# A change to a kernel

A Trainium2 kernel in raw Bass. Each change is traced through the code before it is run; then its result is given, and at the end why.

## The inputs

From the reference program:

~~~python
D_MODEL = 2048
BATCH = 1
SEQ = 256
DEPTH = 1
HEAD_DIM = 128
N_HEADS_SB = 8
N_HEADS_MOBA = 8
W_SB = N_HEADS_SB * HEAD_DIM
W_MOBA = N_HEADS_MOBA * HEAD_DIM
W_MIX = W_SB + W_MOBA
SB_BLOCK = 128
MOBA_BLOCK = 256
MOBA_TOP_K = 3
MOBA_Q_CHUNK = 16
ROPE_DIM = HEAD_DIM // 4
ROPE_THETA = 500000.0
N_MEM = 256
N_HEADS_X = 4
W_X = N_HEADS_X * HEAD_DIM
D_FF = ((8 * D_MODEL + 3 * 256 - 1) // (3 * 256)) * 256
EPS = 1e-6
ATTN_SCALE = HEAD_DIM ** -0.5
kernel_name = "hybrid_stickbreak_moba_memxattn_swiglu"
_drawn_inputs = setup_inputs
def setup_inputs(seed: int = 0) -> dict:
    key = jax.random.key(seed)
    ks = jax.random.split(key, 16)
    def w(k, fan_in, fan_out):
        return jax.random.normal(k, (fan_in, fan_out), jnp.float32) * fan_in ** -0.5
    def gain(k, n):
        return 1.0 + 0.01 * jax.random.normal(k, (n,), jnp.float32)
    x = jax.random.normal(ks[0], (BATCH, SEQ, D_MODEL), jnp.float32)
    mem = jax.random.normal(ks[1], (BATCH, N_MEM, D_MODEL), jnp.float32)
    offset = jax.random.randint(ks[2], (BATCH, 1), 0, 4096, dtype=jnp.int32)
    positions = offset + jnp.arange(SEQ, dtype=jnp.int32)[None, :]
    return {
        "x": x,
        "mem": mem,
        "positions": positions,
        "g_mix": gain(ks[3], D_MODEL),
        "w_in": w(ks[4], D_MODEL, 3 * W_SB + 3 * W_MOBA),
        "g_out_sb": gain(ks[5], W_SB),
        "g_out_moba": gain(ks[6], W_MOBA),
        "w_out": w(ks[7], W_MIX, D_MODEL),
        "g_xattn": gain(ks[8], D_MODEL),
        "g_mem": gain(ks[9], D_MODEL),
        "w_xq": w(ks[10], D_MODEL, W_X),
        "w_xkv": w(ks[11], D_MODEL, 2 * W_X),
        "w_xo": w(ks[12], W_X, D_MODEL),
        "g_ffn": gain(ks[13], D_MODEL),
        "w_gate_up": w(ks[14], D_MODEL, 2 * D_FF),
        "w_down": w(ks[15], D_FF, D_MODEL),
        "g_final": gain(jax.random.fold_in(key, 99), D_MODEL),
    }
def setup_inputs(seed=0):
    import zlib
    import numpy as np
    out = dict(_drawn_inputs(seed))
    spreads = {}
    factors = {'g_mix': 5.329,
     'g_out_sb': 8.0,
     'g_out_moba': 8.0,
     'g_xattn': 8.0,
     'g_mem': 8.0,
     'g_ffn': 8.0,
     'g_final': 5.694}
    for name, (base, spread) in spreads.items():
        noise = np.random.default_rng([zlib.crc32(name.encode()), seed]).standard_normal(out[name].shape)
        drawn = base * np.exp(spread * noise) if base else spread * noise
        out[name] = __import__('jax').numpy.asarray(drawn.astype(out[name].dtype))
    for name, factor in factors.items():
        out[name] = (out[name] * factor).astype(out[name].dtype)
    return out
~~~

## The kernel

This version passes the check below. Parts that the changes do not touch are left out, as marked.

~~~python
from contextlib import ExitStack
import numpy as np
import concourse.bass as bass
from concourse import mybir
from concourse.alu_op_type import AluOpType as ALU
F32 = mybir.dt.float32
F32R = mybir.dt.float32r
I32 = mybir.dt.int32
ACT = mybir.ActivationFunctionType
AX = mybir.AxisListType
P = 128
D = 2048
S = 256
HALVES = S // P
N_MEM = 256
HD = 128
W_GROUP = 512
HEADS = W_GROUP // HD
N_SB, N_MB = 8, 8
W_SB, W_MB = N_SB * HD, N_MB * HD
ROPE = HD // 4
RHALF = ROPE // 2
# ... lines 23 to 25 left out
SCALE = HD ** -0.5
MASKED = -1e30
KT = D // P
PIECE = 1024
# ... lines 30 to 36 stand in the diff
XP = W_GROUP * W_GROUP // P // PIECE
MIX_STEP = 7 * CP
P_WOUT = GROUPS * MIX_STEP
P_XQ = P_WOUT + TG * CP
P_XO = P_XQ + CP
P_GATE0 = P_XO + TG * XP
P_FFN = P_GATE0 + CP
# ... lines 44 to 52 stand in the diff
T_H = T_XO + TG
T_END = T_H + FC
SPLIT_X, SPLIT_MEM, SPLIT_O, SPLIT_WOUT, SPLIT_XO = (TG * n for n in range(5))
NORM_X, NORM_MEM, NORM_HEADS = 0, 1, 2
NORM_Q = NORM_HEADS + 2 * GROUPS
# ... lines 58 to 61 left out
G_MIX, G_MEM, G_X, G_FFN = 0, KT, 2 * KT, 3 * KT
G_O = 4 * KT
G_ROWS = G_O + KT
TRIG_STEPS = (2.0 ** 20, 2.0 ** 10, 1.0)
def split_two_pi():
    hi, lo = 6.283185307179586, 2.4492935982947064e-16
    parts, rest = [], hi
# ... lines 69 to 73 left out
    return parts + [rest + lo]
class Chain:
    def __init__(self, engine, done, base=0):
        self.engine, self.done, self.base, self.n = engine, done, base, 0
    def __call__(self, instruction):
        self.n += 1
        instruction.then_inc(self.done, 1)
        self.engine.wait_ge(self.done, self.base + self.n)
    def at(self, base):
        self.base, self.n = base, 0
def build(nc, x, mem, positions, g_mix, w_in, g_out_sb, g_out_moba, w_out, g_xattn, g_mem,
          w_xq, w_xkv, w_xo, g_ffn, w_gate_up, w_down, g_final, out):
    place = [(nc.sbuf_base + 31) // 32 * 32]
    def sb(name, shape, dtype=F32, at=None):
        size = 4 * int(np.prod(shape[1:]))
        size = (size + 31) // 32 * 32
        if at is None:
            at = place[0]
            place[0] += size
            assert place[0] <= nc.sbuf_usable_end, (name, place[0])
        return nc.alloc_sbuf_tensor_at(name, shape, dtype, offset=at)
    x_tok = sb("x_tok", [P, HALVES, D])
# ... lines 96 to 101 left out
    t0_hi = sb("t0_hi", [P, KT, S], F32R)
    t0_lo = sb("t0_lo", [P, KT, S], F32R)
# ... lines 104 to 107 left out
    qT = sb("qT", [P, 2, HEADS, S])
    kT = sb("kT", [P, 2, HEADS, S])
# ... lines 110 to 115 left out
    s_a = sb("s_a", [P, 2, W_GROUP])
    s_b = sb("s_b", [P, 2, W_GROUP])
    s_c = sb("s_c", [P, 2, W_GROUP])
    ident = sb("ident", [P, P])
    neg_tri = sb("neg_tri", [P, P])
    neg_one = sb("neg_one", [P, P])
    causal = sb("causal", [P, 3 * P])
    past_one = sb("past_one", [P, 2 * P])
    ident_r = sb("ident_r", [P, P], F32R)
    not_past = sb("not_past", [P, 2 * P], F32R)
    g_rows = sb("g_rows", [G_ROWS, P])
    g_col = sb("g_col", [P, G_ROWS])
    pos_i = sb("pos_i", [P, HALVES], I32)
# ... lines 129 to 150 left out
    wide = s_a[:, :, :].rearrange("p a b -> p (a b)")
    with ExitStack() as ctx:
        psum = ctx.enter_context(nc.psum_tensor("psum", [P, 8, 512], F32))
        def pair(n):
            return psum[:, 2 * n:2 * n + 2, :]
        def down_bank(hf, c):
            return psum[:, (2 * (c // 2) if hf == 0 else 6 - 2 * (c // 2)) + c % 2, :]
        def sem(name):
# ... lines 159 to 164 stand in the diff
        raw_landed = [sem(f"raw_landed{s}") for s in range(SLOTS)]
# ... lines 166 to 171 stand in the diff
        t_done = sem("t_done")
        t_hi_ready = sem("t_hi_ready")
        t_out = sem("t_out")
# ... lines 175 to 204 left out
        final_ready = sem("final_ready")
        out_written = sem("out_written")
        act_step = sem("act_step")
# ... lines 208 to 213 stand in the diff
                sp.wait_ge(lo_ready, n + 1)
                dst = w_raw[:, s, :]
                if len(src.shape) == 3:
                    dst = dst.rearrange("p (t c) -> p t c", t=src.shape[1])
                sp.dma_start(dst, src).then_inc(raw_landed[s], 16)
            def load_chunk(n, w, col, pieces=CP):
                for j in range(pieces):
                    rows = w[2 * j * P:(2 * j + 2) * P, bass.ds(col, W_GROUP)]
                    load(n + j, j % SLOTS, rows.rearrange("(t p) c -> p t c", p=P))
            for c in range(TG):
                cols = slice(c * W_GROUP, (c + 1) * W_GROUP)
                sp.dma_start(x_tok[:, :, cols], x[0, :, cols].rearrange("(h p) c -> p h c", p=P)) \
                    .then_inc(x_landed[c], 16)
            with sp.Fori(0, GROUPS) as i:
                for c in range(6):
                    load_chunk(MIX_STEP * i + c * CP, w_in, W_GROUP * i + c * W_SB)
# ... lines 230 to 232 left out
            for e, (h, half) in enumerate(XQ_PIECES):
                rows = w_xq[half * D // 2:(half + 1) * D // 2, h * HD:(h + 1) * HD]
                load(P_XQ + e, e % SLOTS, rows.rearrange("(t p) c -> p t c", p=P))
            for e, (c, half) in enumerate(XO_PIECES):
                rows = w_xo[2 * half * P:(2 * half + 2) * P, c * W_GROUP:(c + 1) * W_GROUP]
                load(P_XO + e, e % SLOTS, rows.rearrange("(t p) c -> p t c", p=P))
# ... lines 239 to 243 left out
            with sp.Fori(0, FK // SLOTS) as i:
                for j in range(DOWN_STEP):
                    rows = w_down[bass.ds(SLOTS * P * i + (j // 2) * P, P),
                                  (j % 2) * PIECE:(j % 2 + 1) * PIECE]
                    load(P_DOWN + DOWN_STEP * i + j, j % SLOTS, rows)
            for hf in range(HALVES):
                for q in range(2):
                    sp.wait_ge(final_ready, 2 * hf + q + 1)
                    sp.dma_start(out[0, hf * P:(hf + 1) * P, q * PIECE:(q + 1) * PIECE],
                                 x_tok[:, hf, q * PIECE:(q + 1) * PIECE]).then_inc(out_written, 16)
            sp.wait_ge(out_written, 16 * 2 * HALVES)
# ... lines 255 to 270 stand in the diff
            pool.affine_select(out=diag, in_=diag, compare_op=ALU.is_ge, fill=MASKED,
                               base=0, pattern=[[0, 2], [-1, P]], channel_multiplier=1)
            keys = [t[:, 0:2 * P].rearrange("p (b t) -> p b t", b=2)
                    for t in (past_one, s_a[:, 0, :], not_past)]
            for src, dst, fill in ((keys[0], keys[0], 0.0), (keys[1], keys[2], MASKED)):
                ins = pool.affine_select(out=dst, in_=src, compare_op=ALU.is_ge, fill=fill,
                                         base=-1, pattern=[[0, 2], [1, P]], channel_multiplier=-1)
            chain(ins)
            pool.tensor_copy(ident_r[:, :], ident[:, :]).then_inc(consts_ready, 1)
            pool.wait_ge(pos_landed, 16)
            chain(pool.tensor_copy(pos_f[:, :], pos_i[:, :]))
# ... lines 282 to 284 left out
            chain(ins)
            magic = 1.5 * 2.0 ** 23
            for scale in TRIG_STEPS:
                chain(pool.tensor_scalar(turns[:, :], ang[:, :], 1.0 / (2 * np.pi * scale), None,
                                         ALU.mult))
                chain(pool.tensor_scalar(turns[:, :], turns[:, :], magic, None, ALU.add))
                chain(pool.tensor_scalar(turns[:, :], turns[:, :], -magic, None, ALU.add))
                for part in split_two_pi():
                    chain(pool.tensor_scalar(cos_arg[:, :], turns[:, :], part * scale, None,
                                             ALU.mult))
                    chain(pool.tensor_tensor(ang[:, :], ang[:, :], cos_arg[:, :], ALU.subtract))
            below_pi = 3.1415925
            chain(pool.tensor_scalar(ang[:, :], ang[:, :], below_pi, None, ALU.min))
            chain(pool.tensor_scalar(ang[:, :], ang[:, :], -below_pi, None, ALU.max))
            pool.tensor_scalar(cos_arg[:, :], ang[:, :], 0.0, None, ALU.max)
            chain(pool.tensor_scalar(turns[:, :], ang[:, :], 0.0, None, ALU.min))
            chain(pool.tensor_tensor(cos_arg[:, :], cos_arg[:, :], turns[:, :], ALU.subtract))
# ... lines 302 to 304 left out
            def rotate(which):
                v = qk_tok[:, which, :, :].rearrange("p h (n d) -> p h n d", n=HEADS)
                x1, x2 = v[:, :, :, 0:RHALF], v[:, :, :, RHALF:ROPE]
                shape = [P, HALVES, HEADS, RHALF]
                cos, sin = (t[:, :, :].unsqueeze(2).to_broadcast(shape) for t in (cos_t, sin_t))
# ... lines 310 to 313 left out
                chain(pool.tensor_tensor(r[3], x1, sin, ALU.mult))
# ... lines 315 to 317 left out
            start = chain.n
            with pool.Fori(0, GROUPS) as i:
                chain.at(start + steps * i)
                for h in range(HEADS):
                    pool.wait_ge(sp_ready, HEADS * i + h + 1)
                    pool.tensor_tensor(s_a[:, h % 2, 0:2 * P], s_a[:, h % 2, 0:2 * P],
                                       past_one[:, :], ALU.mult).then_inc(sp_masked, 1)
# ... lines 325 to 329 left out
        def _(act):
            chain = Chain(act, act_step)
            def hi(n, s):
                act.wait_ge(raw_landed[s], 4 * n + (16 - 4 * s))
                act.wait_ge(piece_used, n + 1)
                act.copy(w_hi[:, s, :], w_raw[:, s, :]).then_inc(hi_ready, 1)
            def turned_hi(t, dst, tile0, gain0, banks):
                act.wait_ge(t_done, t + 1)
                for b in range(2):
                    for kk in (2 * b, 2 * b + 1):
                        ins = act.activation(dst[:, tile0 + kk, :],
                                             banks[:, b, (kk % 2) * S:(kk % 2 + 1) * S], ACT.Copy,
                                             scale=g_col[:, gain0 + kk:gain0 + kk + 1])
                    ins.then_inc(t_hi_ready, 1)
            def evacuate(n_end, banks, dst, rstd):
                act.wait_ge(piece_used, n_end + SLOTS)
                for hf in range(HALVES):
                    ins = act.activation(dst[:, hf, :], banks[:, hf, :], ACT.Copy,
                                         scale=rstd[:, hf:hf + 1])
                ins.then_inc(evac, 1)
            def inverse_root(norm, cols):
                act.wait_ge(ms_ready, norm + 1)
                chain(act.activation(ln_ms[:, 0:cols], ms[:, 0:cols], ACT.Ln))
                act.activation(rs[:, 0:cols], ln_ms[:, 0:cols], ACT.Exp, scale=-0.5) \
                    .then_inc(root_ready, 1)
            def square_heads(group):
                act.wait_ge(heads_done, group + 1)
                for hf in range(HALVES):
                    ins = act.activation(s_a[:, hf, :], pair(3)[:, hf, :], ACT.Square)
                ins.then_inc(ssq_ready, 1)
            def exponentials(n, h, last, scales=None):
                act.wait_ge(max_ready, n + 1)
                b = h % 2
                for hf, cols in ((0, slice(0, last)), (1, slice(last, 512 if last == S else 3 * P))):
                    ins = act.activation(s_b[:, b, cols], s_a[:, b, cols], ACT.Exp,
                                         bias=negmax[:, b, hf:hf + 1],
                                         scale=SCALE if scales is None else scales[:, hf:hf + 1],
                                         accum_out=rowsum[:, hf * HEADS + h:hf * HEADS + h + 1])
                ins.then_inc(p_ready, 1)
            def square_input(norm, src, part):
                hf, q = part // 2, part % 2
                at = 4 * norm + part
                chain(act.activation(wide, src[:, hf, q * PIECE:(q + 1) * PIECE], ACT.Square,
# ... lines 373 to 408 stand in the diff
                            act.wait_ge(rstd_ready, 1)
                        if 9 <= s < 13:
                            square_input(NORM_MEM, o_tok, s - 9)
                        if s == 14:
                            inverse_root(NORM_MEM, HALVES)
                            act.wait_ge(rstd_ready, 2)
                        if s == 16:
                            act.wait_ge(trig_args, 1)
# ... lines 417 to 421 left out
                    if s % CP == CP - 1:
                        c = s // CP
                        dst = [qk_tok[:, 0], qk_tok[:, 1], v_tok[:, 0], qk_tok[:, 0],
                               qk_tok[:, 1], v_tok[:, 1], kvx_tok[:, i]][c]
                        evacuate(n0 + s + 1, pair(c % 2), dst, rstd_m if c == 6 else rstd_x)
                    for h in range(HEADS):
                        if s == 3 * CP + 4 * h:
                            b = h % 2
                            act.wait_ge(z_done, HEADS * i + h + 1)
                            chain(act.activation(s_b[:, b, 0:384], pair(2)[:, b, 0:384], ACT.Abs))
                            chain(act.activation(s_b[:, b, 0:384], s_b[:, b, 0:384], ACT.Exp,
# ... lines 433 to 445 left out
                    if i == GROUPS - 1 and s in (50, 53):
                        c = (s - 50) // 3
                        turned_hi(T_O + c, t0_hi, 4 * c, G_O + 4 * c, pair(1))
# ... lines 449 to 451 left out
            def square_chunk(first, c):
                act.wait_ge(resid, first + c + 1)
                for hf in range(HALVES):
                    at = hf * TG + c
# ... lines 456 to 471 left out
            def q_copy(h, e):
                act.wait_ge(piece_used, P_XQ + e + 1 + SLOTS)
                act.copy(qT[:, 0, h, :], pair(1)[:, h % 2, 0:S]).then_inc(evac, 1)
            def head_hi(h):
                act.wait_ge(heads_done, 2 * GROUPS + h + 1)
                act.copy(t0_hi[:, h, :], pair(3)[:, h % 2, 0:S]).then_inc(o_hi_ready, 1)
# ... lines 478 to 503 left out
            for s in range(TG * XP):
                n = P_XO + s + LEAD
                hi(n, n % SLOTS)
# ... lines 507 to 510 left out
                if s in (4, 5, 7):
                    c = (4, 5, 7).index(s)
                    turned_hi(T_XO + c, t1_hi, 4 * c, G_FFN + 4 * c, pair(2))
            for s in range(CP):
                n = P_GATE0 + s + LEAD
                hi(n, n % SLOTS)
                if s == 1:
                    turned_hi(T_XO + TG - 1, t1_hi, KT - 4, G_FFN + KT - 4, pair(2))
# ... lines 519 to 528 left out
            with act.Fori(0, FC - 1) as i:
                for s in range(2 * CP):
                    n = P_FFN + 2 * CP * i + s
                    hi(n + LEAD, (s + LEAD) % SLOTS)
                    if s == 0:
                        silu(i, n)
            for s in range(CP):
                n = P_FFN + 2 * CP * (FC - 1) + s
                hi(n + LEAD, (s + LEAD) % SLOTS)
                if s == 0:
                    silu(FC - 1, n)
            def h_upper(k, s):
                act.wait_ge(piece_used, 2 * k + (P_DOWN + SLOTS - 2 * SLOTS + 2))
# ... lines 542 to 552 stand in the diff
            act.preload_act_table_set("natural_log_exp_and_others")
            with act.Fori(0, FK // SLOTS - 1) as i:
                down(i)
            down(FK // SLOTS - 1, last=True)
            for hf in range(HALVES):
                for c in range(TG):
                    act.wait_ge(resid, 2 * TG + hf * TG + c + 1)
                    ins = act.activation(wide[:, 0:W_GROUP],
                                         x_tok[:, hf, c * W_GROUP:(c + 1) * W_GROUP],
                                         ACT.Square, accum_out=ssq[:, hf * TG + c:hf * TG + c + 1])
                    chain(ins)
# ... lines 564 to 566 left out
        def _(dve):
            chain = Chain(dve, dve_step)
            def lo(n, s):
                dve.wait_ge(hi_ready, n + 1)
                dve.tensor_tensor(w_lo[:, s, :], w_raw[:, s, :], w_hi[:, s, :].bitcast(F32),
                                  ALU.subtract).then_inc(lo_ready, 1)
            def turned_lo(group, dst, dst_hi, tile0, gain0, banks):
                for b in range(2):
                    dve.wait_ge(t_hi_ready, 2 * group + b + 1)
                    for kk in (2 * b, 2 * b + 1):
                        ins = dve.scalar_tensor_tensor(
                            out=dst[:, tile0 + kk, :],
                            in0=banks[:, b, (kk % 2) * S:(kk % 2 + 1) * S],
                            scalar=g_col[:, gain0 + kk:gain0 + kk + 1],
                            in1=dst_hi[:, tile0 + kk, :].bitcast(F32),
                            op0=ALU.mult, op1=ALU.subtract)
                ins.then_inc(t_out, 1)
            def turned_out(t, dst, scale):
                dve.wait_ge(t_done, t + 1)
                for b in range(2):
                    ins = dve.tensor_scalar(
                        dst[:, 2 * b:2 * b + 2, :].rearrange("p n t -> p (n t)"),
                        pair(2)[:, b, :], scale, None, ALU.mult)
                ins.then_inc(t_out, 1)
            def refine(norm, cols, dst):
# ... lines 592 to 611 left out
            def head_outputs(norm, softmax, col):
                chain(refine(norm, 8, fac[:, 0:8]))
                if softmax:
                    chain(dve.tensor_tensor(fac[:, 0:8], fac[:, 0:8], rden[:, 0:8], ALU.mult))
                scale_heads(o_tok, col)
            def scale_heads(dst, col):
                for hf in range(HALVES):
                    f = fac[:, hf * HEADS:(hf + 1) * HEADS].unsqueeze(2).to_broadcast([P, HEADS, HD])
                    ins = dve.tensor_tensor(
                        dst[:, hf, bass.ds(col, W_GROUP)].rearrange("p (n d) -> p n d", n=HEADS),
                        pair(3)[:, hf, :].rearrange("p (n d) -> p n d", n=HEADS), f, ALU.mult)
                ins.then_inc(o_out, 1)
            def scores_out(n, h, mask):
# ... lines 625 to 627 left out
                last = P if mask else S
                if mask:
                    ins = dve.tensor_tensor(s_a[:, b, 0:width], pair(2)[:, 0, 0:width],
                                            causal[:, :], ALU.add)
                else:
                    ins = dve.tensor_copy(s_a[:, b, 0:width], pair(2)[:, 0, 0:width])
                ins.then_inc(s_out, 1)
                dve.wait_ge(s_out, n + 1)
                dve.tensor_reduce(negmax[:, b, 0:1], s_a[:, b, 0:last], AX.X, ALU.max)
                chain(dve.tensor_reduce(negmax[:, b, 1:2], s_a[:, b, last:width], AX.X, ALU.max))
                if mask:
                    ins = dve.tensor_scalar(negmax[:, b, :], negmax[:, b, :], -SCALE, None, ALU.mult)
# ... lines 640 to 647 left out
            def row_ms(norm, cols, cuts, first=0):
                dve.wait_ge(ssq_ready, norm + 1)
                part = ssq[:, first:first + cols * cuts]
                chain(dve.tensor_reduce(nt[:, 0:cols], part.rearrange("p (n c) -> p n c", c=cuts),
                                        AX.X, ALU.add))
                dve.tensor_scalar(ms[:, 0:cols], nt[:, 0:cols], 1.0 / D, EPS, ALU.mult, ALU.add) \
                    .then_inc(ms_ready, 1)
# ... lines 655 to 674 stand in the diff
                            row_ms(NORM_X, HALVES, 2)
                            refine(NORM_X, HALVES, rstd_x[:, :]).then_inc(rstd_ready, 1)
                        if s == 14:
# ... lines 678 to 686 stand in the diff
                            dve.wait_ge(log_ready, HEADS * i + h + 1)
                            dve.scalar_tensor_tensor(out=s_a[:, b, 0:384],
                                                     in0=pair(2)[:, b, 0:384], scalar=0.0,
                                                     in1=s_b[:, b, 0:384], op0=ALU.max,
                                                     op1=ALU.add).then_inc(sp_ready, 1)
                        if s == 46 + 2 * h:
                            scores_out(HEADS * i + h, h, True)
# ... lines 694 to 705 stand in the diff
                    if s == 55:
                        head_squares(NORM_HEADS + 2 * i + 1, True)
                        head_outputs(NORM_HEADS + 2 * i + 1, True, W_SB + W_GROUP * i)
            def add_residual(n_end, banks, c):
                dve.wait_ge(piece_used, n_end + SLOTS)
                for hf in range(HALVES):
                    x_part = x_tok[:, hf, c * W_GROUP:(c + 1) * W_GROUP]
                    ins = dve.tensor_tensor(x_part, banks[:, hf, :], x_part, ALU.add)
                ins.then_inc(resid, 1)
            for s in range(TG * CP):
                n = P_WOUT + s + LEAD
                lo(n, n % SLOTS)
                if s in (0, 3):
                    c = 2 + s // 3
                    turned_lo(SPLIT_O + c, t0_lo, t0_hi, 4 * c, G_O + 4 * c, pair(2))
                if s == 6:
                    turned_out(T_KX, kT[:, 0], 1.0)
                if s % CP == CP - 1:
                    add_residual(P_WOUT + s + 1, pair((s // CP + 1) % 2), s // CP)
                if s >= CP and s % CP == 2:
                    c = s // CP - 1
                    turned_lo(SPLIT_WOUT + c, t1_lo, t1_hi, 4 * c, G_X + 4 * c, pair(2))
            def diagonals(h):
# ... lines 729 to 731 left out
                chain(dve.reciprocal(inv, sums))
                for hf in range(HALVES):
                    ins = dve.tensor_scalar(qk_tok[:, 0, h % 2, hf * P:(hf + 1) * P], ident[:, :],
                                            inv[:, hf:hf + 1], None, ALU.mult)
                ins.then_inc(diag_ready, 1)
            def head_lo(h):
                dve.wait_ge(o_hi_ready, h + 1)
                dve.tensor_tensor(t0_lo[:, h, :], pair(3)[:, h % 2, 0:S],
                                  t0_hi[:, h, :].bitcast(F32), ALU.subtract).then_inc(o_out, 1)
            cross = GROUPS * HEADS
            for s in range(CP):
                n = P_XQ + s + LEAD
                lo(n, n % SLOTS)
# ... lines 745 to 769 left out
            for s in range(TG * XP):
# ... lines 771 to 781 left out
                if s in (4, 5, 7):
                    c = (4, 5, 7).index(s)
                    turned_lo(SPLIT_XO + c, t1_lo, t1_hi, 4 * c, G_FFN + 4 * c, pair(2))
            for s in range(CP):
                n = P_GATE0 + s + LEAD
                lo(n, n % SLOTS)
                if s == 1:
                    turned_lo(SPLIT_XO + TG - 1, t1_lo, t1_hi, KT - 4, G_FFN + KT - 4, pair(2))
# ... lines 790 to 801 left out
            def hidden_turned(i):
# ... lines 803 to 807 left out
                ins.then_inc(t_out, 1)
            with dve.Fori(0, FC - 1) as i:
                for s in range(2 * CP):
                    n = P_FFN + 2 * CP * i + s
                    lo(n + LEAD, (s + LEAD) % SLOTS)
# ... lines 813 to 816 left out
            for s in range(CP):
                n = P_FFN + 2 * CP * (FC - 1) + s
                lo(n + LEAD, (s + LEAD) % SLOTS)
            hidden(FC - 1, P_DOWN)
            def h_rest(k, s):
                dve.wait_ge(h_hi_ready, k + 1)
# ... lines 823 to 833 stand in the diff
                down(i)
            down(FK // SLOTS - 1, last=True)
            dve.wait_ge(gfin_landed, 16)
            for hf in range(HALVES):
                for c in range(TG):
                    x_part = x_tok[:, hf, c * W_GROUP:(c + 1) * W_GROUP]
# ... lines 840 to 844 left out
                chain(dve.tensor_reduce(nt[:, 0:1], ssq[:, hf * TG:(hf + 1) * TG], AX.X, ALU.add))
                dve.tensor_scalar(ms[:, 0:1], nt[:, 0:1], 1.0 / D, EPS, ALU.mult, ALU.add) \
                    .then_inc(ms_ready, 1)
                chain(refine(norm, 1, rstd_o[:, hf:hf + 1]))
                for q in range(2):
                    cols = slice(q * PIECE, (q + 1) * PIECE)
                    dve.scalar_tensor_tensor(out=x_tok[:, hf, cols], in0=x_tok[:, hf, cols],
# ... lines 852 to 854 left out
        def _(pe):
            def product(n, banks, t_hi, t_lo, ready=None, hook=None):
                pieces = CP
                for j in range(pieces):
                    s = j % SLOTS
                    if ready is not None and j % 2 == 0:
                        pe.wait_ge(t_out, ready + j // 2 + 1)
                    pe.wait_ge(lo_ready, n + (j + 1 + SLOTS))
                    for kk in range(2):
# ... lines 864 to 866 left out
                        for hf in range(HALVES):
                            th = t_hi[:, k, hf * P:(hf + 1) * P]
                            tl = t_lo[:, k, hf * P:(hf + 1) * P]
                            first, last = k == 0, k == 2 * pieces - 1
                            pe.matmul(banks[:, hf, :], lhsT=th, rhs=wh, start=first, stop=False)
                            pe.matmul(banks[:, hf, :], lhsT=th, rhs=wl, start=False, stop=False)
                            mm = pe.matmul(banks[:, hf, :], lhsT=tl, rhs=wh, start=False, stop=last)
# ... lines 874 to 876 left out
            def turn(banks, src, n_blocks=4):
                for kk in range(n_blocks):
                    for hf in range(HALVES):
                        at = (kk % 2) * S + hf * P
                        mm = pe.transpose(banks[:, kk // 2, at:at + P],
# ... lines 882 to 897 stand in the diff
                q0, q1 = qT[:, 0, h, 0:P], qT[:, 0, h, P:S]
                pe.matmul(z[:, 0:P], lhsT=k0, rhs=q0, start=True, stop=True, skip_group_check=True)
                pe.matmul(z[:, P:2 * P], lhsT=k1, rhs=q1, start=False, stop=True,
# ... lines 901 to 903 left out
            def reverse_sums(n, h):
                pe.wait_ge(sp_masked, n + 1)
                z, sp = pair(2)[:, h % 2, :], s_a[:, h % 2, :]
                pe.matmul(z[:, 0:2 * P], lhsT=ident_r[:, :], rhs=not_past[:, :], start=False,
# ... lines 908 to 922 left out
            def scores(h):
                sc = pair(2)[:, 0, :]
                q0, q1 = qT[:, 1, h, 0:P], qT[:, 1, h, P:S]
                k0, k1 = kT[:, 1, h, 0:P], kT[:, 1, h, P:S]
# ... lines 927 to 930 left out
            def turn_probs(n, h, blocks):
                pe.wait_ge(p_ready, n + 1)
                for b, src in enumerate(blocks):
                    mm = pe.transpose(pair(2)[:, 1, b * P:(b + 1) * P],
# ... lines 935 to 959 stand in the diff
                        z_scores(n, h)
                    if s == 3 * CP + 4 * h + 2:
                        reverse_sums(n, h)
                    if s == 3 * CP + 4 * h + 5:
                        if h == 0 and i:
                            pe.wait_ge(o_out, 2 * i)
                        pe.wait_ge(w_exp, n + 1)
# ... lines 967 to 973 stand in the diff
                    if s == 48 + 2 * h:
                        if h >= 1:
                            pe.wait_ge(pt_out, n)
# ... lines 977 to 983 left out
                if s == 42:
                    pe.wait_ge(rotated, 2 * i + 1)
                    pe.wait_ge(w_exp, HEADS * i + HEADS)
# ... lines 987 to 993 stand in the diff
                    pe.wait_ge(t_out, T_O + c)
                    if c == 1:
                        pe.wait_ge(o_out, 2 * i + 1)
                    turn(pair(1), o_tok[:, :, c * W_GROUP:(c + 1) * W_GROUP])
            for i in range(GROUPS):
                for c in range(7):
# ... lines 1000 to 1003 left out
                    th, tl = (t1_hi, t1_lo) if c == 6 else (t0_hi, t0_lo)
# ... lines 1005 to 1007 left out
            def turn_x(t, c, first):
                pe.wait_ge(resid, first + c + 1)
                pe.wait_ge(t_out, t)
                turn(pair(2), x_tok[:, :, c * W_GROUP:(c + 1) * W_GROUP])
            def w_out_hook(c, j):
                if c == 0 and j in (0, 3):
                    g = 2 + j // 3
                    pe.wait_ge(t_out, T_O + g)
                    pe.wait_ge(pt_out, GROUPS * HEADS)
                    pe.wait_ge(o_out, g + 1)
                    turn(pair(2), o_tok[:, :, g * W_GROUP:(g + 1) * W_GROUP])
                if c == 0 and j == 6:
                    pe.wait_ge(evac, 7 * GROUPS)
                    pe.wait_ge(t_out, T_KX)
                    turn(pair(2), kvx_tok[:, 0])
                if c and j == 2:
                    turn_x(T_WOUT + c - 1, c - 1, 0)
            pe.wait_ge(t_out, T_O + 2)
            for c in range(TG):
                if c == 1:
                    pe.wait_ge(evac, 7 * GROUPS)
                if c >= 2:
                    pe.wait_ge(resid, c - 1)
                product(P_WOUT + c * CP, pair((c + 1) % 2), t0_hi, t0_lo,
                        ready=T_O if c == 0 else None, hook=lambda j: w_out_hook(c, j))
            cross = GROUPS * HEADS
            def cross_scores(h):
                pe.wait_ge(evac, 7 * GROUPS + h + 1)
                if h == 0:
                    pe.wait_ge(t_out, T_XO)
# ... lines 1038 to 1044 left out
            def cross_probs(h):
# ... lines 1046 to 1048 left out
                for kt in range(2):
                    for hf in range(HALVES):
                        at = kt * S + hf * P
# ... lines 1052 to 1056 left out
            def cross_output(h):
                pe.wait_ge(pt_out, cross + h + 1)
                if h >= 2:
                    pe.wait_ge(o_out, 2 * GROUPS + h - 1)
# ... lines 1061 to 1067 left out
            for e, (h, half) in enumerate(XQ_PIECES):
                s = e % SLOTS
                pe.wait_ge(lo_ready, P_XQ + e + 1 + SLOTS)
                if half == 0:
                    pe.wait_ge(t_out, T_WOUT + 2)
                    if h >= 2:
                        pe.wait_ge(evac, 7 * GROUPS + h - 1)
                else:
                    pe.wait_ge(t_out, T_XO)
# ... lines 1077 to 1103 left out
            for e, (c, half) in enumerate(XO_PIECES):
# ... lines 1105 to 1107 left out
                if e in (0, 2):
                    pe.wait_ge(o_out, 2 * GROUPS + 2 * half + 2)
                pe.wait_ge(lo_ready, P_XO + e + 1 + SLOTS)
# ... lines 1111 to 1133 left out
            def turn_h(i):
                pe.wait_ge(h_ready, i + 2)
                pe.wait_ge(t_out, i + T_H)
                turn(pair(2), qk_tok[:, 1])
# ... lines 1138 to 1146 left out
            def down_part(kk, j, q, hf, first=False, last=False):
# ... lines 1148 to 1154 left out
                return pe.matmul(o, lhsT=tl, rhs=wh, start=False, stop=last, skip_group_check=True)
            def down(i, tiles=SLOTS, first=False):
                for kk in range(tiles):
                    pe.wait_ge(h_split, SLOTS * i + kk + 1)
                    for j in range(2):
                        if first and kk == 0:
                            if j == 0:
                                pe.wait_ge(silu_out, FC)
                            else:
                                turn_h(FC - 1)
                                pe.wait_ge(t_out, T_END)
                        pe.wait_ge(lo_ready, DOWN_STEP * i + (P_DOWN + 2 * kk + j + 1 + SLOTS))
# ... lines 1167 to 1169 left out
                        mm.then_inc(piece_used, 1)
            down(0, first=True)
            with pe.Fori(1, FK // SLOTS - 1) as i:
# ... lines 1173 to 1181 stand in the diff
INPUTS = ["x", "mem", "positions", "g_mix", "w_in", "g_out_sb", "g_out_moba", "w_out", "g_xattn",
          "g_mem", "w_xq", "w_xkv", "w_xo", "g_ffn", "w_gate_up", "w_down", "g_final"]
def kernel(**inputs):
# ... lines 1185 to 1188 left out
    for name in INPUTS:
        a = np.ascontiguousarray(inputs[name])
        arrays[f"in_{name}"] = a
        args.append(nc.dram_tensor(f"in_{name}", a.shape, mybir.dt.from_np(a.dtype),
# ... lines 1193 to 1196 left out
~~~

## The check

Each version is built for the chip and then run in the instruction-level simulator with its race detector on. The run must end, and the outputs must be finite and agree with the reference within bounds. A version can fail by a data race, a semaphore race, a deadlock, NaN or inf, wrong values, a read of memory that it has not written, or a refusal by the build. The simulator fills memory that was never written with NaN and refuses most reads of bytes that still belong to an earlier tile.

## Change 1, to the kernel above

~~~diff
--- before.py
+++ after.py
@@ -30,7 +30,7 @@
 SLOTS = 4
 CP = KT * W_GROUP // PIECE
 TG = D // W_GROUP
-LEAD = 2
+LEAD = 3
 GROUPS = W_SB // W_GROUP
 FC = D_FF // W_GROUP
 FK = D_FF // P
@@ -44,9 +44,10 @@
 P_DOWN = P_FFN + (2 * FC - 1) * CP
 P_END = P_DOWN + 2 * FK
 DOWN_STEP = 2 * SLOTS
-T_MEM = TG
-T_MIX = T_MEM + TG
-T_O = T_MIX + 4 * GROUPS
+T_MEM = TG + 2
+T_SB = [TG, T_MEM + TG + 2]
+T_MB = [T_MEM + TG, T_MEM + TG + 4]
+T_O = T_MB[1] + 2
 T_KX = T_O + TG
 T_WOUT = T_KX + 1
 T_XO = T_WOUT + TG
@@ -159,6 +160,7 @@
             return ctx.enter_context(nc.semaphore(name))
         x_landed = [sem(f"x_landed{c}") for c in range(TG)]
         mem_landed = [sem(f"mem_landed{c}") for c in range(TG)]
+        g_mix_landed = sem("g_mix_landed")
         gains_landed = sem("gains_landed")
         pos_landed = sem("pos_landed")
         gfin_landed = sem("gfin_landed")
@@ -166,6 +168,7 @@
         hi_ready = sem("hi_ready")
         lo_ready = sem("lo_ready")
         piece_used = sem("piece_used")
+        ident_ready = sem("ident_ready")
         consts_ready = sem("consts_ready")
         gains_turned = sem("gains_turned")
         gains_ready = sem("gains_ready")
@@ -208,6 +211,8 @@
         dve_step = sem("dve_step")
         pool_step = sem("pool_step")
         block = ctx.enter_context(nc.Block())
+        gain_rows = [(g_mix, G_MIX), (g_mem, G_MEM), (g_xattn, G_X), (g_ffn, G_FFN),
+                     (g_out_sb, G_O), (g_out_moba, G_O + W_SB // P)]
         @block.sync
         def _(sp):
             def load(n, s, src):
@@ -255,16 +260,24 @@
         @block.gpsimd
         def _(pool):
             chain = Chain(pool, pool_step)
+            chain(pool.memset(ident[:, :], 0.0))
+            pool.affine_select(out=ident[:, :], in_=ident[:, :], compare_op=ALU.not_equal, fill=1.0,
+                               base=0, pattern=[[-1, P]], channel_multiplier=1) \
+                .then_inc(ident_ready, 1)
+            for g, at in gain_rows[1:]:
+                n = g.shape[0] // P
+                pool.dma_start(g_rows[at:at + n, :], g.rearrange("(t p) -> t p", p=P)) \
+                    .then_inc(gains_landed, 16)
+            pool.dma_start(pos_i[:, :], positions[0, :].rearrange("(h p) -> p h", p=P),
+                           allow_slow_non_contiguous=True).then_inc(pos_landed, 16)
             for b in range(RHALF):
                 pool.memset(inv_freq[:, b:b + 1], float(np.float32(THETA ** (-2.0 * b / ROPE))))
             pool.memset(neg_one[:, :], -1.0)
-            pool.memset(ident[:, :], 0.0)
             pool.memset(neg_tri[:, :], -1.0)
             pool.memset(causal[:, :], 0.0)
             pool.memset(past_one[:, :], 1.0)
             chain(pool.memset(s_a[:, 0, 0:2 * P], 0.0))
-            pool.affine_select(out=ident[:, :], in_=ident[:, :], compare_op=ALU.not_equal, fill=1.0,
-                               base=0, pattern=[[-1, P]], channel_multiplier=1)
+            pool.wait_ge(ident_ready, 1)
             pool.affine_select(out=neg_tri[:, :], in_=neg_tri[:, :], compare_op=ALU.is_ge, fill=0.0,
                                base=0, pattern=[[-1, P]], channel_multiplier=1)
             diag = causal[:, 0:2 * P].rearrange("p (b t) -> p b t", b=2)
@@ -373,36 +386,33 @@
                                      accum_out=ssq[:, at:at + 1]))
                 if part == 3:
                     act.sem_inc(ssq_ready, 1)
-            rows = [(g_mix, G_MIX), (g_mem, G_MEM), (g_xattn, G_X), (g_ffn, G_FFN),
-                    (g_out_sb, G_O), (g_out_moba, G_O + W_SB // P)]
-            for g, at in rows:
-                n = g.shape[0] // P
-                act.dma_start(g_rows[at:at + n, :], g.rearrange("(t p) -> t p", p=P)) \
-                    .then_inc(gains_landed, 16)
-            act.dma_start(pos_i[:, :], positions[0, :].rearrange("(h p) -> p h", p=P),
-                          allow_slow_non_contiguous=True) \
-                .then_inc(pos_landed, 16)
+            act.dma_start(g_rows[0:KT, :], g_mix.rearrange("(t p) -> t p", p=P)) \
+                .then_inc(g_mix_landed, 16)
             act.wait_ge(gains_ready, 1)
             turned_hi(0, t0_hi, 0, G_MIX, pair(2))
             for c in range(TG):
                 cols = slice(c * W_GROUP, (c + 1) * W_GROUP)
                 act.dma_start(o_tok[:, :, cols], mem[0, :, cols].rearrange("(h p) c -> p h c", p=P)) \
                     .then_inc(mem_landed[c], 16)
+            hi(0, 0)
+            hi(1, 1)
             turned_hi(1, t0_hi, 4, G_MIX + 4, pair(3))
-            hi(0, 0)
-            turned_hi(2, t0_hi, 8, G_MIX + 8, pair(2))
-            turned_hi(3, t0_hi, 12, G_MIX + 12, pair(3))
-            hi(1, 1)
+            hi(2, 2)
             act.preload_act_table_set("natural_log_exp_and_others")
             for i in range(GROUPS):
                 n0 = MIX_STEP * i
                 for s in range(MIX_STEP):
                     hi(n0 + s + LEAD, (s + LEAD) % SLOTS)
                     if i == 0:
-                        if s in (0, 2, 4, 5):
-                            square_input(NORM_X, x_tok, (0, 2, 4, 5).index(s))
-                        if s in (1, 3, 5, 7):
-                            c = s // 2
+                        if s in (0, 2):
+                            c = 2 + s // 2
+                            turned_hi(c, t0_hi, 4 * c, G_MIX + 4 * c, pair(c))
+                        if s in (1, 3, 4, 5):
+                            square_input(NORM_X, x_tok, (1, 3, 4, 5).index(s))
+                        if 19 <= s < 23:
+                            c = s - 19
+                            if c == 0:
+                                act.wait_ge(gains_ready, 2)
                             turned_hi(T_MEM + c, t1_hi, 4 * c, G_MEM + 4 * c, pair(2 + c % 2))
                         if s == 6:
                             inverse_root(NORM_X, HALVES)
@@ -542,11 +552,11 @@
                 act.copy(h_hi[:, s, :], hT[:, bass.ds(k, 1), :].rearrange("p k t -> p (k t)")) \
                     .then_inc(h_hi_ready, 1)
             def down(i, last=False):
-                for kk in range(SLOTS):
-                    if not (last and kk == SLOTS - 1):
-                        h_upper(SLOTS * i + kk + 1, (kk + 1) % SLOTS)
-                        for j in (0, 1):
-                            hi(P_DOWN + LEAD + DOWN_STEP * i + 2 * kk + j, (2 * kk + j + LEAD) % SLOTS)
+                for j in range(DOWN_STEP):
+                    if j % 2 == 0 and not (last and j == DOWN_STEP - 2):
+                        h_upper(SLOTS * i + j // 2 + 1, (j // 2 + 1) % SLOTS)
+                    if not (last and j >= DOWN_STEP - LEAD):
+                        hi(P_DOWN + LEAD + DOWN_STEP * i + j, (j + LEAD) % SLOTS)
             act.wait_ge(t_out, T_END - 1)
             act.dma_start(gfin[:, :], g_final.partition_broadcast(P)).then_inc(gfin_landed, 16)
             h_upper(0, 0)
@@ -655,20 +665,28 @@
             dve.sem_inc(lo_ready, SLOTS)
             dve.sem_inc(h_ready, 1)
             dve.wait_ge(gains_turned, 1)
-            dve.tensor_copy(g_col[:, :], psum[:, 0, 0:G_ROWS]).then_inc(gains_ready, 1)
+            dve.tensor_copy(g_col[:, 0:KT], psum[:, 0, 0:KT]).then_inc(gains_ready, 1)
             dve.wait_ge(gains_ready, 1)
-            for c in range(TG):
-                turned_lo(c, t0_lo, t0_hi, 4 * c, G_MIX + 4 * c, pair(2 + c % 2))
-                if c in (1, 3):
-                    lo(c // 2, c // 2)
+            turned_lo(0, t0_lo, t0_hi, 0, G_MIX, pair(2))
+            lo(0, 0)
+            lo(1, 1)
+            turned_lo(1, t0_lo, t0_hi, 4, G_MIX + 4, pair(3))
+            lo(2, 2)
             for i in range(GROUPS):
                 n0 = MIX_STEP * i
-                t0 = 4 * i + T_MIX
                 for s in range(MIX_STEP):
                     lo(n0 + s + LEAD, (s + LEAD) % SLOTS)
                     if i == 0:
-                        if s in (1, 3, 5, 7):
-                            c = s // 2
+                        if s in (0, 2):
+                            c = 2 + s // 2
+                            turned_lo(c, t0_lo, t0_hi, 4 * c, G_MIX + 4 * c, pair(c))
+                        if s == 11:
+                            dve.wait_ge(gains_turned, 2)
+                            dve.tensor_copy(g_col[:, KT:G_ROWS], pair(3)[:, 0, KT:G_ROWS]) \
+                                .then_inc(gains_ready, 1)
+                            dve.wait_ge(gains_ready, 2)
+                        if 19 <= s < 23:
+                            c = s - 19
                             turned_lo(SPLIT_MEM + c, t1_lo, t1_hi, 4 * c, G_MEM + 4 * c,
                                       pair(2 + c % 2))
                         if s == 6:
@@ -678,9 +696,9 @@
                             row_ms(NORM_MEM, HALVES, 2, first=4)
                             refine(NORM_MEM, HALVES, rstd_m[:, :]).then_inc(rstd_ready, 1)
                     if s == CP + 2:
-                        turned_out(t0, qT[:, 0], SCALE)
+                        turned_out(T_SB[i], qT[:, 0], SCALE)
                     if s == 2 * CP + 2:
-                        turned_out(t0 + 1, kT[:, 0], 1.0)
+                        turned_out(T_SB[i] + 1, kT[:, 0], 1.0)
                     for h in range(HEADS):
                         if s == 3 * CP + 4 * h + 1:
                             b = h % 2
@@ -694,12 +712,12 @@
                         if s == 48 + 2 * h:
                             probs_out(HEADS * i + h, h, 3 * P)
                     if s == 42:
-                        turned_out(t0 + 2, qT[:, 1], 1.0)
+                        turned_out(T_MB[i], qT[:, 1], 1.0)
                     if s == 43:
                         head_squares(NORM_HEADS + 2 * i, False)
                     if s == 44:
                         head_outputs(NORM_HEADS + 2 * i, False, W_GROUP * i)
-                        turned_out(t0 + 3, kT[:, 1], 1.0)
+                        turned_out(T_MB[i] + 1, kT[:, 1], 1.0)
                     if i == GROUPS - 1 and s in (50, 53):
                         c = (s - 50) // 3
                         turned_lo(SPLIT_O + c, t0_lo, t0_hi, 4 * c, G_O + 4 * c, pair(1))
@@ -823,11 +841,11 @@
                 dve.tensor_tensor(h_lo[:, s, :], hT[:, bass.ds(k, 1), :].rearrange("p k t -> p (k t)"),
                                   h_hi[:, s, :].bitcast(F32), ALU.subtract).then_inc(h_split, 1)
             def down(i, last=False):
-                for kk in range(SLOTS):
-                    if not (last and kk == SLOTS - 1):
-                        h_rest(SLOTS * i + kk + 1, (kk + 1) % SLOTS)
-                        for j in (0, 1):
-                            lo(P_DOWN + LEAD + DOWN_STEP * i + 2 * kk + j, (2 * kk + j + LEAD) % SLOTS)
+                for j in range(DOWN_STEP):
+                    if j % 2 == 0 and not (last and j == DOWN_STEP - 2):
+                        h_rest(SLOTS * i + j // 2 + 1, (j // 2 + 1) % SLOTS)
+                    if not (last and j >= DOWN_STEP - LEAD):
+                        lo(P_DOWN + LEAD + DOWN_STEP * i + j, (j + LEAD) % SLOTS)
             h_rest(0, 0)
             hidden_turned(FC - 1)
             with dve.Fori(0, FK // SLOTS - 1) as i:
@@ -882,16 +900,14 @@
                                           src[:, hf, kk * P:(kk + 1) * P], ident[:, :])
                 mm.then_inc(t_done, 1)
             pe.sem_inc(piece_used, SLOTS)
-            pe.wait_ge(consts_ready, 1)
-            for c in range(TG):
+            pe.wait_ge(ident_ready, 1)
+            pe.wait_ge(g_mix_landed, 16)
+            pe.transpose(psum[:, 0, 0:KT], g_rows[0:KT, :], ident[0:KT, 0:KT]) \
+                .then_inc(gains_turned, 1)
+            for c in range(2):
                 pe.wait_ge(x_landed[c], 16)
-                if c >= 2:
-                    pe.wait_ge(t_out, c - 1)
-                turn(pair(2 + c % 2), x_tok[:, :, c * W_GROUP:(c + 1) * W_GROUP])
-                if c == 1:
-                    pe.wait_ge(gains_landed, 16 * 6)
-                    pe.transpose(psum[:, 0, 0:G_ROWS], g_rows[:, :], ident[0:G_ROWS, 0:G_ROWS]) \
-                        .then_inc(gains_turned, 1)
+                turn(pair(2 + c), x_tok[:, :, c * W_GROUP:(c + 1) * W_GROUP])
+            pe.wait_ge(gains_ready, 1)
             def z_scores(n, h):
                 z = pair(2)[:, h % 2, :]
                 k0, k1 = kT[:, 0, h, 0:P], kT[:, 0, h, P:S]
@@ -935,25 +951,36 @@
                                       s_b[:, h % 2, src * P:(src + 1) * P], ident[:, :])
                 mm.then_inc(pt_done, 1)
             def mixer_hook(i, s):
-                t0 = 4 * i + T_MIX
-                if i == 0 and s in (1, 3, 5, 7):
-                    c = s // 2
+                if i == 0 and s in (0, 2):
+                    c = 2 + s // 2
+                    pe.wait_ge(x_landed[c], 16)
+                    pe.wait_ge(t_out, c - 1)
+                    turn(pair(c), x_tok[:, :, c * W_GROUP:(c + 1) * W_GROUP])
+                if i == 0 and s == 11:
+                    pe.wait_ge(gains_landed, 16 * 5)
+                    pe.wait_ge(t_out, TG)
+                    pe.transpose(pair(3)[:, 0, 0:G_ROWS], g_rows[:, :],
+                                 ident[0:G_ROWS, 0:G_ROWS]).then_inc(gains_turned, 1)
+                if i == 0 and 19 <= s < 23:
+                    c = s - 19
                     pe.wait_ge(mem_landed[c], 16)
-                    pe.wait_ge(t_out, T_MEM + c - 1)
+                    pe.wait_ge(t_out, T_MEM if c == 0 else T_MEM + c - 1)
+                    pe.wait_ge(gains_ready, 2)
                     turn(pair(2 + c % 2), o_tok[:, :, c * W_GROUP:(c + 1) * W_GROUP])
                 if s == CP + 2:
                     pe.wait_ge(evac, 7 * i + 1)
-                    pe.wait_ge(t_out, t0)
+                    pe.wait_ge(t_out, T_SB[i])
                     turn(pair(2), qk_tok[:, 0])
                 if s == 2 * CP + 2:
                     pe.wait_ge(evac, 7 * i + 2)
-                    pe.wait_ge(t_out, t0 + 1)
+                    pe.wait_ge(t_out, T_SB[i] + 1)
                     turn(pair(2), qk_tok[:, 1])
                 for h in range(HEADS):
                     n = HEADS * i + h
                     if s == 3 * CP + 4 * h:
                         if h == 0:
-                            pe.wait_ge(t_out, t0 + 2)
+                            pe.wait_ge(t_out, T_MB[i])
+                            pe.wait_ge(consts_ready, 1)
                             pe.wait_ge(evac, 7 * i + 3)
                         if h >= 2:
                             pe.wait_ge(w_exp, n - 1)
@@ -967,7 +994,7 @@
                         values(h, v_tok[:, 0])
                     if s == 46 + 2 * h:
                         if h == 0:
-                            pe.wait_ge(t_out, t0 + 4)
+                            pe.wait_ge(t_out, T_MB[i] + 2)
                         else:
                             pe.wait_ge(s_out, n)
                         scores(h)
@@ -987,7 +1014,7 @@
                     turn(pair(2), qk_tok[:, 0])
                 if s == 44:
                     pe.wait_ge(rotated, 2 * i + 2)
-                    pe.wait_ge(t_out, t0 + 3)
+                    pe.wait_ge(t_out, T_MB[i] + 1)
                     turn(pair(2), qk_tok[:, 1])
                 if i == GROUPS - 1 and s in (50, 53):
                     c = (s - 50) // 3
@@ -1173,9 +1200,9 @@
                 down(i)
             down(FK // SLOTS - 1, tiles=SLOTS - 2)
             pe.wait_ge(h_split, FK)
-            pe.wait_ge(lo_ready, P_END + SLOTS)
             for hf in range(HALVES):
                 for c in range(TG):
+                    pe.wait_ge(lo_ready, P_END - 1 + c // 2 + SLOTS)
                     for kk in (SLOTS - 2, SLOTS - 1):
                         mm = down_part(kk, c // 2, c % 2, hf, last=kk == SLOTS - 1)
                     mm.then_inc(bank_done, 1)
~~~

### Trace

1. The hunks in order, without judgement.
 - `LEAD` goes 2 to 3: the `w_hi`/`w_lo` lookahead on ACT and DVE.
 - `T_MEM`, `T_SB`, `T_MB`, `T_O`: indices into `t_done`/`t_out`.
 - New semaphores `g_mix_landed` and `ident_ready`; `gain_rows` is hoisted.
 - Pool: `ident` first, then gain and position DMAs, then the other constants, including the memset of `s_a[:, 0, 0:2 * P]`.
 - ACT prologue and mixer: x chunks 2 and 3 at s 0 and 2, `square_input` of x at 1, 3, 4, 5, mem `turned_hi` at 19 to 22.
 - ACT `down`: one `hi` per j.
 - DVE: `g_col` in two parts, the same reordering, `turned_out` indices, `down`.
 - PE: waits `ident_ready`, transposes 16 gain rows into bank 0, the rest at s 11 into bank 6; mem turns at 19 to 22; `consts_ready` is waited at s 24; tail `lo_ready` waits are split.

2. Constants: CP = 16*512/1024 = 8, TG = 4, GROUPS = 2, MIX_STEP = 56. D_FF = 5632, FC = 11, FK = 44. Turn order for i=0 is x0..x3 (0 to 3), q at s 10 (4), k at s 18 (5), mem (6 to 9), q at 42 (10), k at 44 (11). `T_SB[0]` = 4, `T_MEM` = 6 and `T_MB[0]` = 10 match. For i=1: 12, 13, 14, 15, then `T_O` = 16, the same as the old 8 + 8. The DVE emits `t_out` in that order. Closed.

3. Does `LEAD` = 3 overrun a slot or stall? `act.wait_ge(piece_used, n + 1)` starts from a credit of 4, so `hi(n)` needs n-3 pieces used. At step 0, n=3 needs none; at step 1, n=4 needs piece 0, the earlier holder of slot 0; at step 25, n=28 needs piece 24. Thus ACT step s needs piece s-1 used, and PE piece s needs `lo(s)`, done at step s-3. PE reaches hook 0 with `lo(0)`, `t_out` 1 and `gains_ready` 1; ACT step 0 then meets `t_done` 3. Hook 2 needs `t_out` 2, made before the loop. No cycle shows in the printed mixer lines. The hooks in the cross-attention part are left out.

4. Is the tail consistent? The last `down` has i=10. `hi` runs for j 0 to 4, so the last piece is P_DOWN+3+80+4 = P_DOWN+87 = P_END-1. It needs 84 down pieces used; PE with `tiles=SLOTS - 2` uses pieces 80 to 83, making exactly 84. For `c // 2` = 0 the PE reads pieces 84 and 86, count P_END-1 plus the credit 4; for 1 it needs 85 and 87, P_END plus 4. `P_END - 1 + c // 2 + SLOTS` gives both. `h_upper` runs to tile 43 at j=4. Closed.

5. Gains. Five Pool DMAs give 80, matching `16 * 5`; `g_mix_landed` covers rows 0 to 15. The 16-row transpose writes bank 0, and `pe.wait_ge(gains_ready, 1)` precedes products there. The second writes bank 6 after `t_out` 4, when both readers of x3 are through; mem chunk 1 re-enters pair(3) after `gains_ready` 2. The new DVE copy covers columns `KT:G_ROWS`, apart from the x gains ACT may be reading. Legal and ordered.

6. The wait `pe.wait_ge(consts_ready, 1)` left the PE prologue. What did it order? Pool runs `chain(pool.memset(s_a[:, 0, 0:2 * P], 0.0))`, then reads `s_a[:, 0, :]` as `keys[1]` to produce `not_past`. ACT's `square_input` writes `wide`, which is `s_a[:, :, :].rearrange(...)`, the same bytes. Does anything now put ACT's first square after Pool's read?
 ACT's path to s=1: `gains_ready` 1 (from `gains_turned`, from `ident_ready` and `g_mix_landed`), `t_done` up to 3, `raw_landed`, `piece_used` 5. Pool increments `ident_ready` before it issues the memset of `s_a`. `consts_ready` is waited by the PE only at s 24; `trig_args` is waited by ACT only at s 16. None of these reaches back from Pool's `affine_select` to ACT's step 1. Formerly every PE turn, and so every ACT `turned_hi`, came after `consts_ready`. The write of `wide` at s=1 and Pool's memset and read of `s_a` are therefore unordered. The architecture page of the Trainium skill says engines run in parallel and are ordered only through semaphores. This is a data race on SBUF.

7. The mem path has a similar question: who orders `square_input(NORM_MEM, o_tok, s - 9)` at s 9 to 12 after the DMAs into `o_tok`? `square_input` contains no wait of its own on a landing semaphore. The ACT lines from the prologue to s=16 stand printed, and none waits `mem_landed`. Formerly `turned_hi` of mem chunk 3 at s=7 waited `t_done`, which PE raised after `mem_landed[3]`. Now PE waits `mem_landed[c]` first at s 19.
 Of the PE, ACT step 9 needs only piece 8 used, and of the landing semaphores hooks 0 and 2 wait `x_landed` alone. ACT issued the DMAs itself, but the Trainium skill's DMA page makes the full semaphore count the sign that data has landed; issuing gives no such order. So the ACT read of `o_tok` and the DMA writes are unordered: a second race.

8. Is the x square equally exposed? At s=1, part 0 reads columns 0 to 1023, chunks 0 and 1; `turned_hi(1)` followed `x_landed[0]` and `[1]`. At s=3, part 1 reads chunks 2 and 3; `turned_hi(3)` at s=2 followed both landings. This one closes.

9. Other moved Pool results: `past_one` is used by Pool itself after its chain. `not_past` and `ident_r` are read by PE in `reverse_sums` at s 26, after the `consts_ready` wait at s 24. `ident` is covered by `ident_ready`.

10. Weighing: both races lack an ordering on every schedule. The `s_a` one comes first in program order (ACT s=1 against Pool's constants), then `o_tok` at s=9. An early square could spoil `not_past`, but with the detector on, the unordered accesses are the first thing expected. The forecast is a data race.

Verdict before the run: it fails with a data race (chance of passing: 4 in 100).

### Result

The version failed with a data race.

~~~text
RaceCondition: Single-core race (core 0)
WRITE(s_a_67) without proper synchronization with prior op READ(s_a_67) which is Pool instruction #38, but this WRITE is only synchronized with Pool instructions through #7.
Prior Instruction I-965 :  PL TensorScalarAffineSelect out=[dt.float32r@not_past_76_set:[[256, 128], [1, 256]]] in=[R[Pool_val_-246811958_966], dt.float32@s_a_67_set:[[1024, 128], [1, 256]]] base=-1 pattern=[[0, 2], [1, 128]] channel_multiplier=-1 compare_op=AluOpType.is_ge fill_value=nan  update:S[pool_step]++1
Current Instruction I-1157 : ACT Activation out=[dt.float32@s_a_67_set:[[1024, 128], [1, 1024]], dt.float32@ssq_88_set:[[16, 128], [1, 1]]] in=[dt.float32@x_tok_49_set:[[4096, 128], [1, 1024]], 0, 1, 0] func=ActivationFunctionType.Square  update:S[act_step]++1
  Fil
~~~

## Trying a fix

Step 6 found this fault. Pool instruction #38 is the `affine_select` that reads `s_a` into `not_past`. The ACT Square write of `s_a` is `square_input` part 0, and it is synchronized with Pool only through #7. Step 7's `o_tok` race is the same kind of slip; the patch mends both.

~~~diff
--- before.py
+++ after.py
@@ -408,4 +408,6 @@
                             c = 2 + s // 2
                             turned_hi(c, t0_hi, 4 * c, G_MIX + 4 * c, pair(c))
+                        if s == 1:
+                            act.wait_ge(consts_ready, 1)
                         if s in (1, 3, 4, 5):
                             square_input(NORM_X, x_tok, (1, 3, 4, 5).index(s))
@@ -418,4 +420,7 @@
                             inverse_root(NORM_X, HALVES)
                             act.wait_ge(rstd_ready, 1)
+                        if s in (9, 10):
+                            for c in (2 * (s - 9), 2 * (s - 9) + 1):
+                                act.wait_ge(mem_landed[c], 16)
                         if 9 <= s < 13:
                             square_input(NORM_MEM, o_tok, s - 9)
~~~

`consts_ready` rises after Pool has waited for its read of `s_a`, so every square follows it. Part 0 of mem reads chunks 0 and 1, part 1 chunks 2 and 3; each pair is waited for first, and parts 2 and 3 reread them. Pool's constants need nothing from ACT, and ACT issued the mem DMAs earlier, so neither wait closes a cycle. The remaining risk is a fault of `LEAD = 3` in left-out lines of the cross-attention or feed-forward parts. Chance of passing: 82 in 100.

The patched version passed the check.

The pass bears out the wait on `consts_ready`, and it cures the `s_a` race; the patched version was not run on a chip. The waits on `mem_landed` were not tested alone. ACT's first square no longer overlaps Pool's constant setup; the rest of the change stays. "parts 2 and 3 reread them" is inexact: with `hf` = 1 they read the second half of those chunks, which the same DMAs bring.

## Why change 1 failed

The rule is that of the Trainium skill's architecture page: engines are ordered by semaphores alone. In the passing kernel `pe.wait_ge(consts_ready, 1)` preceded every PE turn, and ACT's `turned_hi` waits on `t_done` carried it on to the squares.

A chip lacks the order too: a square that lands between Pool's memset and its read would put squared x into the source of `not_past`. Whether ACT gets there first is a matter of timing, and was not run.

The trace in hindsight. The forecast was right. Step 6 decided it, naming the pair that the message prints.

One statement in step 6 says more than a semaphore guarantees: "Pool increments `ident_ready` before it issues the memset of `s_a`". The increment rides on the completion of the `ident` select, and `pool.wait_ge(ident_ready, 1)` stands after the memset. The finding does not depend on it.

Step 1 is loose in saying that the PE transposes "the rest at s 11": that transpose takes all of `g_rows[:, :]`, and only the DVE copy is cut to columns `KT:G_ROWS`. Nothing turns on it.

Step 7's second race, ACT reading `o_tok` before `mem_landed`, is sound by the code, but no message shows it. The patched version does not have it: waits on `mem_landed` 0 and 1 at s = 9, and on 2 and 3 at s = 10, match the chunks of parts 0 and 1, and parts 2 and 3 follow on the same engine.

Recounted and standing: the turn indices 4, 6, 10, 12, 14, 16, the piece counts and the tail's 84 to 87. Step 3 left the hooks of the cross-attention part open; the patched version keeps `LEAD = 3` and its run ended without a deadlock.

To carry over. When a startup wait such as `consts_ready` is narrowed or moved later, list every buffer that the setup borrows as scratch and every DMA landing that the old chain implied, and check that the first access by each engine still has a semaphore path to them, the engine that issued the DMA included.
